# A change to a kernel

A Trainium2 kernel in raw Bass. Each change is traced through the code before it is run; then its result is given, and at the end why.

## The inputs

From the reference program:

~~~python
D_MODEL = 1024
BATCH = 1
SEQ = 256
DEPTH = 2
RET_HEADS = 4
RET_QK_DIM = 128
RET_V_DIM = 256
RET_CHUNK = 128
SB_HEADS = 8
SB_HEAD_DIM = 128
SB_BLOCK = 128
D_FF = 4 * D_MODEL
ROPE_BASE = 10000.0
NORM_EPS = 1e-6
GN_EPS = 1e-5
RET_QK = RET_HEADS * RET_QK_DIM
RET_V = RET_HEADS * RET_V_DIM
SB_W = SB_HEADS * SB_HEAD_DIM
IN_SIZES = (RET_QK, RET_QK, RET_V, RET_V, SB_W, SB_W, SB_W, D_MODEL, D_MODEL)
D_IN = RET_QK * 2 + RET_V * 2 + SB_W * 3 + D_MODEL * 2
DEPTH_2 = 1
D_MIX = D_MODEL
POOL_WINDOWS = (2, 4, 8, 16)
POOL_GROUPS = len(POOL_WINDOWS)
POOL_CH = 64
POOL_WIDTH = POOL_GROUPS * POOL_CH
MAX_WIN = max(POOL_WINDOWS)
HGRN_WIDTH = D_MIX - POOL_WIDTH
HGRN_HEAD_DIM = 128
HGRN_HEADS = HGRN_WIDTH // HGRN_HEAD_DIM
CHUNK = 64
D_FF_2 = 4 * D_MODEL
RMS_EPS = 1e-5
IN_WIDTH = POOL_WIDTH + 4 * HGRN_WIDTH
_drawn_inputs = setup_inputs
def setup_inputs(seed=0):
    out = dict(first_inputs(seed))
    for name, value in second_inputs(seed + 1).items():
        if name != "x":
            out[name + "_2"] = value
    return out
def setup_inputs(seed=0):
    import zlib
    import numpy as np
    out = dict(_drawn_inputs(seed))
    spreads = {}
    factors = {'hgrn_norm_g_2': 2.67}
    for name, (base, spread) in spreads.items():
        noise = np.random.default_rng([zlib.crc32(name.encode()), seed]).standard_normal(out[name].shape)
        drawn = base * np.exp(spread * noise) if base else spread * noise
        out[name] = __import__('jax').numpy.asarray(drawn.astype(out[name].dtype))
    for name, factor in factors.items():
        out[name] = (out[name] * factor).astype(out[name].dtype)
    return out
~~~

## The kernel

This version passes the check below. Parts that the changes do not touch are left out, as marked.

~~~python
import math
from contextlib import ExitStack
import numpy as np
import concourse.bass as bass
from concourse import mybir
F32 = mybir.dt.float32
F32R = mybir.dt.float32r
U32 = mybir.dt.uint32
U8 = mybir.dt.uint8
ALU = mybir.AluOpType
ACT = mybir.ActivationFunctionType
X_AXIS = mybir.AxisListType.X
P = 128
D = 1024
T = 256
TILES = T // P
KT = D // P
DEPTH = 2
HALF = 512
# ... lines 20 to 32 left out
NORM_EPS, RMS_EPS, GN_EPS = 1e-6, 1e-5, 1e-5
SLOTS = 4
AHEAD = 3
MIX_PIECES, MLP_PIECES, MIX2_PIECES = 44, 32, 17
LAYER_PIECES = MIX_PIECES + MLP_PIECES
FF_PAIRS = MLP_PIECES // 2
MIX_USES, MLP_USES, MIX2_USES = 36, FF_PAIRS, 13
LAYER_USES = MIX_USES + MLP_USES
ALL_PIECES = DEPTH * LAYER_PIECES + MIX2_PIECES - 1 + MLP_PIECES
ASIDE = "f1"
class Place:
    def __init__(self, fixed, *terms):
        self.fixed = fixed + sum(reg * stride for reg, stride in terms if isinstance(reg, int))
        self.terms = tuple(t for t in terms if not isinstance(t[0], int))
    def __add__(self, n):
        return Place(self.fixed + n, *self.terms)
    def slot(self, n):
        assert all(stride % n == 0 for _, stride in self.terms)
        return self.fixed % n
    def count(self, more=0, per=1):
        v = self.fixed // per + more
        for reg, stride in self.terms:
            v = reg * (stride // per) + v
        return v
# ... lines 57 to 70 left out
    before = (s < t).astype(f)
# ... lines 72 to 85 left out
def build(nc, x, w_in, p_ret, p_sb, w_out, w_up, w_down, g_mix, g_mlp, g_final, norm_mix_g_2, w_in_2, pool_w_2,
# ... lines 87 to 89 left out
    with ctx:
# ... lines 91 to 95 left out
        def place(name, shape, dtype, offset=None):
            size = int(np.prod(shape[1:])) * mybir.dt.size(dtype)
            if offset is None:
                offset = at[0]
                at[0] += -(-size // 32) * 32
            assert base + offset + size <= slab_base(nc, 0), name
            return nc.alloc_sbuf_tensor_at(name, shape, dtype, offset=base + offset)
        PIECE = 2048
        HALVES = slice(0, PIECE // 2), slice(PIECE // 2, PIECE)
        raw_at = at[0]
        raw = place("raw", [P, SLOTS, PIECE], F32)
        w_lo = place("w_lo", [P, SLOTS, PIECE], F32R, raw_at)
        w_hi = place("w_hi", [P, SLOTS, PIECE], F32R)
        xs = place("xs", [P, TILES, D], F32)
        hT = place("hT", [P, KT, 2 * T], F32R)
        gain = place("gain", [P, 2, D], F32)
        htok_at = at[0]
        htok = place("htok", [P, TILES, D], F32)
        gain_row_at = htok_at + D * 4
# ... lines 115 to 121 stand in the diff
        row_scale = place("row_scale", [P, 2], F32)
        row_bias = place("row_bias", [P, 2], F32)
        meansq = place("meansq", [P, 2], F32)
        rstd = place("rstd", [P, 2], F32)
        powers = place("powers", [P, 2], F32)
        rms_eps = place("rms_eps", [P, 1], F32)
        norm_eps = place("norm_eps", [P, 2], F32)
# ... lines 129 to 146 left out
        sbv = place("sbv", [P, TILES, D], F32)
# ... lines 148 to 168 left out
        squares = place("squares", [P, D], F32, squares_at)
        uT = place("uT", [P, 3, 2, 2 * T], F32R, u_at)
        us = place("us", [P, 2, T], F32, y_at)
        junk = place("junk", [P, 2, HALF], F32, y_at)
        usq = place("usq", [P, 2, T], F32, y_at + 2 * T * 4)
        wide = place("wide", [P, TILES, D], F32, squares_at)
        wide_sq = place("wide_sq", [P, TILES, D], F32, squares_at + TILES * D * 4)
# ... lines 176 to 203 left out
        LB_LOGIT, LB_EXP, LB, ONE_LESS, HNORM, PSCALE, LB_INV, LB_P = range(8)
        ps = ctx.enter_context(nc.psum_tensor("ps", [P, 8, HALF], F32))
        def sem(name):
            return ctx.enter_context(nc.semaphore(name))
        raw_in = [sem(f"raw_in{i}") for i in range(SLOTS)]
        hi_ready = sem("hi_ready")
        lo_ready = sem("lo_ready")
        piece_used = sem("piece_used")
        pair_act = sem("pair_act")
        pair_free = sem("pair_free")
        consts_in, decay_in, masks_in = sem("consts_in"), sem("decay_in"), sem("masks_in")
        x_in = [sem("x_in0"), sem("x_in1")]
        ident_in, row_in, row_spread, first_half = (sem(n) for n in ("ident_in", "row_in", "row_spread", "first_half"))
        gain_in = [sem("gain_in0"), sem("gain_in1")]
        small_set = sem("small_set")
        x_ready, row_gained = sem("x_ready"), sem("row_gained")
        sq_ready = sem("sq_ready")
        wide_ready, wide_sq_ready, wide_step = (sem(n) for n in ("wide_ready", "wide_sq_ready", "wide_step"))
        mean_ready = sem("mean_ready")
        rstd_ready, root_log, wide_bias, wide_log, wide_root = (
            sem(n) for n in ("rstd_ready", "root_log", "wide_bias", "wide_log", "wide_root"))
        h_ready = sem("h_ready")
        h_hi, h_lo, row_sq, row_mean, row_ready = (sem(n) for n in ("h_hi", "h_lo", "row_sq", "row_mean", "row_ready"))
        h_turned = sem("h_turned")
        out_full = sem("out_full")
        down_full = sem("down_full")
        z_full, z_masked, z_abs, sb_exp, softplus, log_beta, neg_log_rest = (
            sem(n) for n in ("z_full", "z_masked", "z_abs", "sb_exp", "softplus", "log_beta", "neg_log_rest"))
        after_full, log_weight, weight_exp, sb_out, sb_hi, sb_lo = (
            sem(n) for n in ("after_full", "log_weight", "weight_exp", "sb_out", "sb_hi", "sb_lo"))
        ret_summed, square_rounded = sem("ret_summed"), sem("square_rounded")
        rest_rounded, rest_split = sem("rest_rounded"), sem("rest_split")
        turned, rope_cos, rope_sin, rope_done = (sem(n) for n in ("turned", "rope_cos", "rope_sin", "rope_done"))
        v_summed, ret_scores, ret_decayed, ret_out, ret_squared, ret_var = (
            sem(n) for n in ("v_summed", "ret_scores", "ret_decayed", "ret_out", "ret_squared", "ret_var"))
        ret_log, ret_rstd, ret_normed, ret_gated, ret_hi, ret_lo = (
            sem(n) for n in ("ret_log", "ret_rstd", "ret_normed", "ret_gated", "ret_hi", "ret_lo"))
        gate_clamped, gate_exp, gate_soft, gate_max, gate_sig, gate_done = (
            sem(n) for n in ("gate_clamped", "gate_exp", "gate_soft", "gate_max", "gate_sig", "gate_done"))
        branch_a, branch_b, merged, merged_hi, merged_lo = (
            sem(n) for n in ("branch_a", "branch_b", "merged", "merged_hi", "merged_lo"))
        u_squared, u_hi, u_lo = (sem(n) for n in ("u_squared", "u_hi", "u_lo"))
        consts2_in, cols_in, pads_zero, pool_w_zero, pool_w_in = (
            sem(n) for n in ("consts2_in", "cols_in", "pads_zero", "pool_w_zero", "pool_w_in"))
        lb_step, pool_step, pool_full, pool_hi = (
            sem(n) for n in ("lb_step", "pool_step", "pool_full", "pool_hi"))
        f_clamped, f_exp, f_soft, f_sig, f_k, f_done, span_done = (
            sem(n) for n in ("f_clamped", "f_exp", "f_soft", "f_sig", "f_k", "f_done", "span_done"))
        silu_clamped, silu_exp, silu_soft, silu_sig, silu_done, g_scaled = (
            sem(n) for n in ("silu_clamped", "silu_exp", "silu_soft", "silu_sig", "silu_done", "g_scaled"))
        q_ready, k_even, k_odd, pairs_full, placed_dve, placed_act = (
            sem(n) for n in ("q_ready", "k_even", "k_odd", "pairs_full", "placed_dve", "placed_act"))
        o_full, o_copied, o_squared, o_mean, o_log, o_rstd, o_normed, o_gated, o_hi, y_lo = (
            sem(n) for n in ("o_full", "o_copied", "o_squared", "o_mean", "o_log", "o_rstd", "o_normed", "o_gated",
                             "o_hi", "y_lo"))
# ... lines 259 to 264 stand in the diff
                                           ("wout", 4))
                 for i in range(n)]
        MIXER[4:12] = [(name, i) for i in range(4) for name in ("sbq", "sbk")]
        assert len(MIXER) == MIX_PIECES
        def mixer_piece(k):
            return MIXER[k]
        def mixer_use(k):
            return sum(1 for name, i in MIXER[:k] if name not in ("sbv", "rv") or i % 2)
        def use_of(name, i, L):
            return Place(mixer_use(MIXER.index((name, i))), (L, LAYER_USES))
        BY_TILE = [(0, 0), (0, 1), (1, 0), (1, 1)]
# ... lines 276 to 296 left out
        def ring_piece(k):
            assert k != 1
            return Place(DEPTH * LAYER_PIECES + k - (k > 1))
# ... lines 300 to 348 left out
        def _(sp):
            def piece_in(piece, source):
                sp.wait_ge(piece_used, piece.count(1))
# ... lines 352 to 354 left out
            def gain_load(n, source, read=None):
                sp.wait_ge(*(read or (h_ready, n.count(1) * 4)))
                sp.dma_start(gain[:, n.slot(2), :], source.partition_broadcast(P)).then_inc(gain_in[n.slot(2)], 16)
# ... lines 358 to 386 left out
            for L in range(DEPTH):
                for k in range(MIX_PIECES):
# ... lines 389 to 426 left out
                    if k == 16 and L == 1:
                        sp.wait_ge(pool_w_zero, 1)
                        for g in range(len(WINDOWS)):
                            lo = 64 * (g % 2)
                            sp.dma_start(pool_w[lo:lo + 64, g // 2, lo:lo + 64], pool_w_2[0, g]).then_inc(pool_w_in, 16)
# ... lines 432 to 434 left out
            for k in range(MIX2_PIECES):
# ... lines 436 to 443 left out
                if k == 3:
                    sp.wait_ge(x_ready, 4 * 6)
                    sp.dma_start(counts_c[:, :, :], counts).then_inc(consts2_in, 16)
            mlp_loads(ring_piece(MIX2_PIECES), w_up_2[0], w_down_2[0])
            gain_load(Place(7), final_norm_g_2, (h_ready, 8 + 4 * 5))
            ot = out.rearrange("b (n p) d -> (b n) p d", p=P)
            for t in range(TILES):
                for c in range(2):
                    half = slice(c * HALF, (c + 1) * HALF)
                    if (t, c) == BY_TILE[-1]:
# ... lines 454 to 456 left out
                    sp.dma_start(ot[t][:, half], htok[:, t, half]).then_inc(out_sent, 16)
            sp.wait_ge(out_sent, 16 * 2 * TILES)
        @block.tensor
        def _(pe):
            def mm(o, lhsT, rhs, start, stop):
                return pe.matmul(o, lhsT, rhs, start=start, stop=stop)
            def split_ready(piece):
                pe.wait_ge(lo_ready, piece.count(1))
                s = piece.slot(SLOTS)
                return w_hi[:, s, :], w_lo[:, s, :]
            def across(piece, use, moving):
                pe.wait_ge(hi_ready, piece.count(1) * 2)
                pe.wait_ge(pair_free, use.count(1))
                s = piece.slot(SLOTS)
# ... lines 471 to 480 left out
                last.then_inc(piece_used, 1)
            def three(o, stationary, t, hi, lo, start, stop):
                a, b = stationary[:, t * P:(t + 1) * P], stationary[:, T + t * P:T + (t + 1) * P]
                mm(o, a, hi, start, False)
                mm(o, a, lo, False, False)
                return mm(o, b, hi, False, stop)
            def turn_tile(n, t, c):
                pe.wait_ge(h_ready, n.count(0) * 4 + (8 + 2 * t + c + 1))
                for k in range(4):
                    last = pe.transpose(ps[:, token_bank(t, c), k * P:(k + 1) * P],
                                        htok[:, t, c * HALF + k * P:c * HALF + (k + 1) * P], ident)
                last.then_inc(h_turned, 1)
            def hi_products(piece, use, t):
# ... lines 494 to 496 left out
                else:
                    pe.wait_ge(hi_ready, piece.count(1) * 2)
                    w = w_hi[:, piece.slot(SLOTS), :]
                if t == 0:
                    pe.wait_ge(pair_free, use.count(1))
                tokens = slice(t * P, (t + 1) * P)
# ... lines 503 to 508 left out
            def lo_products(piece, use):
# ... lines 510 to 512 left out
                else:
                    pe.wait_ge(lo_ready, piece.count(1))
                    w = w_lo[:, piece.slot(SLOTS), :]
# ... lines 516 to 519 left out
                last.then_inc(*((aside_used, 1) if piece is ASIDE else (piece_used, 1)))
            def across_by_token(n, pieces, use, between, after):
                turned_at = n.count(0) * 4
                pe.wait_ge(h_lo, turned_at + 2)
                hi_products(pieces[0], use, 0)
                between()
                hi_products(pieces[1], use + 1, 0)
                after()
                pe.wait_ge(h_lo, turned_at + 4)
# ... lines 529 to 534 stand in the diff
                    w = slice(k * D + c * HALF, k * D + (c + 1) * HALF)
                    last = three(ps[:, 4 + 2 * t + c, :], uT[:, slot, k, :], t, hi[:, w], lo[:, w],
                                 first and k == 0, last_one and k == 1)
                return last
            def down(piece, i, first, slot):
                pe.wait_ge(u_lo, i.count(1))
# ... lines 541 to 547 stand in the diff
                with pe.Fori(0, (FF_PAIRS - 4) // 2) as i:
                    here = Place(piece.fixed + 3, *piece.terms, (i, 4))
                    up = Place(use.fixed + 2, *use.terms, (i, 2))
                    for j in range(2):
                        across(here + 2 * j, up + j, hT)
                        down(here + (2 * j + 1), Place(1 + j, *stage, (i, 2)), False, (1 + j) % 2)
                across(piece + 27, use + 14, hT)
                across(piece + 28, use + 15, hT)
                for t in range(TILES):
                    for j, slot in enumerate((1, 0, 2)):
                        if t == 0:
                            pe.wait_ge(u_lo, Place(13 + j, *stage).count(1))
                        for c in range(2):
# ... lines 561 to 567 stand in the diff
                            last.then_inc(piece_used, 1)
            def out_products(piece, i, t, moving):
                hi, lo = split_ready(piece)
                for k in range(4):
                    w = slice(k * HALF, (k + 1) * HALF)
                    last = three(ps[:, 4 + 2 * t + i % 2, :], moving[:, 4 * (i // 2) + k, :], t, hi[:, w], lo[:, w],
                                 i < 2 and k == 0, i >= 2 and k == 3)
                return last
            def out_piece(piece, i, moving=hT):
                for t in range(TILES):
                    last = out_products(piece, i, t, moving)
                last.then_inc(piece_used, 1)
            def out_by_token(n, piece, moving=hT):
# ... lines 581 to 583 left out
                out_products(piece, 2, 1, moving).then_inc(piece_used, 1)
                turn_tile(n, 0, 1)
                out_products(piece + 1, 3, 1, moving).then_inc(piece_used, 1)
# ... lines 587 to 591 left out
            for c in range(2):
                mm(ps[:, 2 + c, :], ones_row[0:1, :], gain_row[0:1, c * HALF:(c + 1) * HALF], True, True).then_inc(row_spread, 1)
# ... lines 594 to 597 left out
            for L in range(DEPTH):
# ... lines 599 to 603 left out
                def stage(name, i):
# ... lines 605 to 611 left out
                    elif name == "sb_after":
# ... lines 613 to 616 left out
                        for j in range(2):
                            bank = ps[:, 6 + j, :]
                            hi, lo = rest_hi[:, j, :], rest_lo[:, j, :]
                            mm(bank[:, 0:CAUSAL], later, hi, True, False)
                            mm(bank[:, 0:CAUSAL], later, lo, False, False)
                            mm(bank[:, P:T], ones, hi[:, T:CAUSAL], False, False)
                            last = mm(bank[:, P:T], ones, lo[:, T:CAUSAL], False, True)
# ... lines 624 to 654 left out
                for k in range(MIX_PIECES):
# ... lines 656 to 658 left out
                    if kind in ("sbv", "rv"):
                        def products(j, t, half):
                            hi, lo = split_ready(piece + j)
# ... lines 662 to 719 left out
            first, use0 = DEPTH * LAYER_PIECES, DEPTH * LAYER_USES
# ... lines 721 to 724 left out
            def joined(piece, use, between):
                hi, lo = split_ready(piece)
# ... lines 727 to 736 left out
                last.then_inc(piece_used, 1)
# ... lines 738 to 770 left out
            def slot(n):
                for kind, i in PAIR_SLOTS.get(n, ()):
                    if kind == "out":
                        pe.wait_ge(placed_act, CROSS - MASKED + 1)
                        for r in range(DIAGS):
                            for j in range(2):
                                h = 2 * r + j
                                o, c = ps[:, 4 + r, j * T:(j + 1) * T], slice(h * P, (h + 1) * P)
# ... lines 779 to 794 left out
            for k in range(MIX2_PIECES):
                kind, i = mixer2_piece(k)
                piece, use = k != 1 and ring_piece(k), Place(use0 + k)
                if kind == "v":
                    hi, lo = split_ready(piece)
                    pe.wait_ge(pair_free, use.count(1))
                    for t in range(TILES):
                        if t == 1:
                            slot(2 * k)
                        for kk in range(KT):
                            w = slice(kk * 256, (kk + 1) * 256)
                            last = three(ps[:, 2 * use.slot(2) + t, 0:256], hT[:, kk, :], t, hi[:, w], lo[:, w],
                                         kk == 0, kk == KT - 1)
                    last.then_inc(piece_used, 1)
                elif kind == "wout":
                    if i < 2:
                        pe.wait_ge(y_lo, 3)
                        out_piece(piece, i, yT)
                    elif i == 2:
                        pe.wait_ge(y_lo, 5)
                        out_by_token(Place(5), piece, yT)
# ... lines 816 to 822 stand in the diff
                s = piece.slot(SLOTS)
                act.wait_ge(raw_in[s], piece.count(1, SLOTS) * 16)
                for half in HALVES:
                    act.activation(w_hi[:, s, half], raw[:, s, half], ACT.Copy).then_inc(hi_ready, 1)
            def carry_cross(piece, use):
                if piece is ASIDE:
                    act.wait_ge(aside_used, 1)
                else:
                    act.wait_ge(piece_used, piece.count(SLOTS + 1))
                b = 2 * use.slot(2)
                act.activation(carry[:, use.slot(2), :, :], ps[:, b:b + 2, T:2 * T], ACT.Copy).then_inc(pair_act, 1)
            def square_sum(n, m, t, c):
                act.wait_ge(x_ready, n.count(0) * 4 + (2 * t + c + 1))
                half = slice(c * HALF, (c + 1) * HALF)
                if t:
                    act.wait_ge(sq_ready, m.count(0) * 4 + c + 1)
                act.activation(junk[:, c, :], xs[:, t, half], ACT.Square, scale=D ** -0.5,
                               accum_out=sumsq[:, 2 * t + c:2 * t + c + 1]).then_inc(sq_ready, 1)
            def inverse_root(n, t, bias):
                c = slice(t, t + 1)
                act.activation(rstd[:, c], sumsq[:, 2 * t + 1:2 * t + 2], ACT.Ln, bias=bias).then_inc(root_log, 1)
                act.wait_ge(root_log, 2 * n + t + 1)
                act.activation(rstd[:, c], rstd[:, c], ACT.Exp, scale=-0.5).then_inc(rstd_ready, 1)
            def norm_root(n, m, t):
                act.wait_ge(sq_ready, m.count(0) * 4 + 2 * (t + 1))
                act.wait_ge(mean_ready, m.count(0) * 2 + (t + 1))
                inverse_root(n, t, meansq[:, t:t + 1])
            def first_root(t):
                act.wait_ge(x_ready, 2 * (t + 1))
                if t:
                    act.wait_ge(sq_ready, 2)
                act.activation(junk[:, :, :].rearrange("p a b -> p (a b)"), xs[:, t, :], ACT.Square, scale=D ** -0.5,
                               accum_out=sumsq[:, 2 * t + 1:2 * t + 2]).then_inc(sq_ready, 2)
                act.wait_ge(sq_ready, 2 * (t + 1))
# ... lines 857 to 862 left out
            def mlp(n, h, stage, piece, use, more, aside=False):
                for t, c in BY_TILE:
                    turned_hi(h, t, c)
                convert(piece + 2)
                for t in range(TILES):
                    act.wait_ge(x_ready, n.count(1) * 4)
                    act.activation(squares[:, :], xs[:, t, :], ACT.Square, scale=D ** -0.5,
                                   accum_out=row_sumsq[:, t:t + 1]).then_inc(row_sq, 1)
                    if t == 0:
                        act.wait_ge(row_sq, stage.count(0) * 2 + 1)
                carry_cross(piece, use)
                convert(piece + 3)
                carry_cross(piece + 1, use + 1)
                convert(piece + 4)
                convert(piece + 5)
                with act.Fori(0, (FF_PAIRS - 4) // 2) as i:
                    here, u = Place(piece.fixed + 3, *piece.terms, (i, 4)), Place(use.fixed + 2, *use.terms, (i, 2))
                    for j in range(2):
                        carry_cross(here + 2 * j, u + j)
                        convert(here + (2 * j + 3))
                        convert(here + (2 * j + 4))
                if aside:
                    act.wait_ge(aside_in, 16)
                    act.activation(aside_hi[:, HALVES[0]], aside_raw[:, HALVES[0]], ACT.Copy)
                    act.activation(aside_hi[:, HALVES[1]], aside_raw[:, HALVES[1]], ACT.Copy).then_inc(aside_hi_ready, 1)
                carry_cross(piece + 27, use + 14)
                convert(piece + 30)
                convert(piece + 31)
                carry_cross(piece + 28, use + 15)
                if more:
                    convert(piece + 32)
            act.preload_act_table_set("natural_log_exp_and_others")
            act.wait_ge(small_set, 6)
            for L in range(DEPTH):
# ... lines 897 to 920 left out
                def stage(name, i):
                    pair, head = Place(i, (L, SB_H // 2)), Place(i, (L, RET_H))
                    if name == "sb_scores":
                        act.wait_ge(z_abs, pair.count(1))
                        act.activation(soft[:, :, :], soft[:, :, :], ACT.Exp).then_inc(sb_exp, 1)
                        act.wait_ge(sb_exp, pair.count(1))
                        act.activation(soft[:, :, :], soft[:, :, :], ACT.Ln, bias=1.0).then_inc(softplus, 1)
# ... lines 928 to 930 left out
                    elif name == "sb_after":
                        act.wait_ge(log_weight, pair.count(1))
                        act.activation(wts[:, :, :], logw[:, :, :], ACT.Exp).then_inc(weight_exp, 1)
# ... lines 934 to 989 left out
            first, use0 = DEPTH * LAYER_PIECES, DEPTH * LAYER_USES
            def wide_square(t, c):
                q = slice(c * HALF, (c + 1) * HALF)
                act.wait_ge(wide_ready, 2 * t + c + 1)
                act.activation(wide_sq[:, t, q], wide[:, t, q], ACT.Square, scale=D ** -0.5,
                               accum_out=wide_sums[:, 2 * t + c:2 * t + c + 1]).then_inc(wide_sq_ready, 1)
# ... lines 996 to 1042 left out
            def forget_bound(i):
                act.wait_ge(f_k, 2 * (i + 1))
                for h in (2 * i, 2 * i + 1):
                    act.activation(hz[:, :, h, :], hz[:, :, h, :], ACT.Identity, scale=hcol[:, ONE_LESS, h:h + 1],
                                   bias=hcol[:, LB, h:h + 1]).then_inc(f_done, 1)
            def silu(n):
                act.wait_ge(silu_clamped, n + 1)
                act.activation(htmp[:, :, :], htmp[:, :, :], ACT.Exp, scale=-1.0).then_inc(silu_exp, 1)
                act.wait_ge(silu_exp, n + 1)
                act.activation(htmp[:, :, :], htmp[:, :, :], ACT.Ln, bias=1.0).then_inc(silu_soft, 1)
                act.wait_ge(silu_soft, n + 1)
                act.activation(htmp[:, :, :], htmp[:, :, :], ACT.Exp, scale=-1.0).then_inc(silu_sig, 1)
            def gate_scale(i):
                act.wait_ge(silu_done, DIAGS + i + 1)
                for h in (2 * i, 2 * i + 1):
                    act.activation(hg[:, h, :], hg[:, h, :], ACT.Copy, scale=hcol[:, HNORM, h:h + 1]).then_inc(g_scaled, 1)
# ... lines 1059 to 1073 left out
            def put(n):
# ... lines 1075 to 1083 left out
                for t in range(TILES):
                    for b in range(CHUNK // m):
                        rows, later = (slice(2 * m * b + m * n, 2 * m * b + m * n + m) for n in (t, 1 - t))
                        last = act.activation(st[rows, t, :, later], o[rows, :, t, m * b:m * (b + 1)], ACT.Copy)
                last.then_inc(placed_act, 1)
            def scale_rows(r):
                act.wait_ge(o_mean, r + 1)
                v = o_scale[:, 2 * r:2 * r + 2, :]
                act.activation(v, ps[:, 4 + r, :].rearrange("p (h t) -> p h t", h=2), ACT.Ln, scale=T / P,
                               bias=rms_eps[:, 0:1]).then_inc(o_log, 1)
                act.wait_ge(o_log, r + 1)
                act.activation(v, v, ACT.Exp, scale=-0.5).then_inc(o_rstd, 1)
# ... lines 1096 to 1098 left out
            for k in range(MIX2_PIECES):
                kind, i = mixer2_piece(k)
                piece, use = ASIDE if k == 1 else ring_piece(k), Place(use0 + k)
                h2 = slice(2 * i, 2 * i + 2)
# ... lines 1103 to 1109 left out
                if k == 11:
                    for r in range(DIAGS):
                        act.wait_ge(o_full, r + 1)
                        o = ps[:, 4 + r, :].rearrange("p (h t) -> p h t", h=2)
                        act.activation(o_square[:, 2 * r:2 * r + 2, :], o, ACT.Square).then_inc(o_squared, 1)
# ... lines 1115 to 1126 left out
                if k < MIX2_PIECES - 1:
                    convert(ring_piece(k + AHEAD))
# ... lines 1129 to 1136 left out
                if k == 11:
                    act.wait_ge(pool_full, 1)
                    act.wait_ge(cols_in, 64)
                    for b in range(2):
                        act.activation(yT[:, b, 0:T], ps[:, 7, b * T:(b + 1) * T], ACT.Copy,
                                       scale=hcol[:, PSCALE, b:b + 1]).then_inc(pool_hi, 1)
# ... lines 1143 to 1149 left out
                if kind == "q":
                    carry_keys(i)
                if k == 7:
                    carry_keys(3)
                if k == 8:
                    carry_keys(5)
                if k == 12:
# ... lines 1157 to 1167 stand in the diff
        def _(pool):
            def means(m, eps):
                for t in range(TILES):
                    pool.wait_ge(sq_ready, m.count(0) * 4 + 2 * t + 1)
                    pool.tensor_scalar(meansq[:, t:t + 1], sumsq[:, 2 * t:2 * t + 1], eps, None,
                                       ALU.add).then_inc(mean_ready, 1)
            def mlp(stage, eps):
                for t in range(TILES):
                    c = slice(t, t + 1)
                    pool.wait_ge(row_sq, stage.count(0) * 2 + (t + 1))
                    pool.tensor_tensor(row_sumsq[:, c], row_sumsq[:, c], eps, ALU.add).then_inc(row_mean, 1)
                    pool.wait_ge(row_mean, stage.count(0) * 2 + (t + 1))
                    pool.tensor_tensor(row_scale[:, c], row_sumsq[:, c], powers[:, 1:2], ALU.pow).then_inc(row_ready, 1)
# ... lines 1181 to 1183 left out
            pool.memset(rms_eps[:, :], RMS_EPS).then_inc(small_set, 1)
            pool.memset(gn_eps[:, :], GN_EPS).then_inc(small_set, 1)
            pool.memset(norm_eps[:, 0:1], NORM_EPS).then_inc(small_set, 1)
            pool.memset(norm_eps[:, 1:2], RMS_EPS).then_inc(small_set, 1)
            pool.memset(ones_row[0:1, :], 1.0).then_inc(small_set, 1)
            pool.wait_ge(small_set, 7)
            pool.sem_inc(piece_used, SLOTS)
# ... lines 1191 to 1193 left out
            pool.sem_inc(row_gained, 4)
            pool.sem_inc(mean_ready, 2)
            for L in range(DEPTH):
                if L:
                    means(Place(L), NORM_EPS)
                else:
                    for t in range(TILES):
                        pool.wait_ge(x_in[t], 16)
                        pool.sem_inc(x_ready, 2)
                for k in range(MIX_PIECES):
                    kind, i = mixer_piece(k)
                    if k == 20 and L == 1:
# ... lines 1206 to 1209 left out
                        pool.tensor_tensor(hcol[:, LB_P, :], lbs[1], hcol[:, LB_INV, :], ALU.mult).then_inc(lb_step, 1)
# ... lines 1211 to 1213 left out
                        pool.tensor_scalar(lbs[3], lbs[2], -1.0, 1.0, ALU.mult, ALU.add).then_inc(lb_step, 1)
                    done = gate_at(kind, i) - 1 if kind in GATES else -1
                    if 0 <= done < RET_H:
                        pool.wait_ge(gate_sig, Place(done, (L, 12)).count(1))
                        g = gr[:, 2 * done:2 * done + 2, :]
                        pool.tensor_tensor(g, g, gtmp[done % 2][:, :, :], ALU.mult).then_inc(gate_done, 1)
                    for name, i in stages(k):
                        pair = Place(i, (L, SB_H // 2))
                        if name == "ret_out":
                            head = Place(i, (L, RET_H))
                            pool.wait_ge(ret_squared, head.count(1))
                            pool.tensor_tensor(rsq[:, 0, :], rsq[:, 0, :], rsq[:, 1, :], ALU.add).then_inc(ret_summed, 1)
                        elif name == "rotate":
# ... lines 1227 to 1229 left out
                            pool.tensor_tensor(v, v, rope_c[:, 0:1, :].to_broadcast([P, RET_H, T]),
                                               ALU.mult).then_inc(rope_cos, 1)
                mlp(Place(0, (L, 1)), norm_eps[:, 0:1])
            first = DEPTH * LAYER_PIECES
            for t in range(TILES):
                c = slice(t, t + 1)
                pool.wait_ge(sq_ready, 8 + 2 * t + 1)
                pool.tensor_scalar(row_bias[:, c], sumsq[:, 2 * t:2 * t + 1], NORM_EPS, RMS_EPS,
                                   ALU.add, ALU.mult).then_inc(wide_step, 1)
                pool.wait_ge(wide_sq_ready, 2 * t + 1)
                pool.wait_ge(wide_step, 2 * t + 1)
                pool.tensor_tensor(row_bias[:, c], row_bias[:, c], wide_sums[:, 2 * t:2 * t + 1],
                                   ALU.add).then_inc(wide_step, 1)
                pool.wait_ge(sq_ready, 8 + 2 * (t + 1))
                pool.tensor_scalar(meansq[:, c], sumsq[:, 2 * t:2 * t + 1], sumsq[:, 2 * t + 1:2 * t + 2], NORM_EPS,
                                   ALU.add, ALU.add).then_inc(mean_ready, 1)
                pool.wait_ge(mean_ready, 4 + (t + 1))
                pool.tensor_tensor(rstd[:, c], meansq[:, c], powers[:, 0:1], ALU.pow).then_inc(rstd_ready, 1)
# ... lines 1248 to 1254 stand in the diff
                s = piece.slot(SLOTS)
                for n in halves:
                    half = HALVES[n]
                    dve.wait_ge(hi_ready, piece.count(0) * 2 + (n + 1))
                    last = dve.tensor_tensor(w_lo[:, s, half], raw[:, s, half], w_hi[:, s, half].bitcast(F32),
                                             ALU.subtract)
                if n:
                    last.then_inc(lo_ready, 1)
            def split_lo(o, hi, value):
                return dve.tensor_tensor(o, value, hi.bitcast(F32), ALU.subtract)
            def add_cross(use, o):
                dve.wait_ge(pair_act, use.count(1))
                b = 2 * use.slot(2)
                dve.tensor_tensor(o, ps[:, b:b + 2, 0:T], carry[:, use.slot(2), :, :], ALU.add).then_inc(pair_free, 1)
            def quarter(t, c):
                return slice(c * HALF, (c + 1) * HALF)
            def gained(n, h, m, t, c):
                q = quarter(t, c)
                dve.wait_ge(x_ready, n.count(0) * 4 + (2 * t + c + 1))
                dve.wait_ge(gain_in[h.slot(2)], h.count(1, 2) * 16)
                dve.tensor_tensor(htok[:, t, q], xs[:, t, q], gain[:, h.slot(2), q], ALU.mult).then_inc(row_gained, 1)
            def norm_rows(m, t, quarters=(0, 1)):
                dve.wait_ge(rstd_ready, m.count(0) * 2 + (t + 1))
                for c in quarters:
                    q = quarter(t, c)
                    dve.wait_ge(row_gained, m.count(0) * 4 + (2 * t + c + 1))
                    dve.tensor_scalar(htok[:, t, q], htok[:, t, q], rstd[:, t:t + 1], None, ALU.mult).then_inc(h_ready, 1)
# ... lines 1282 to 1285 left out
            def down_sum(n, h, stage, piece, t, c):
                q = quarter(t, c)
                if t == 0 and c == 0:
                    dve.wait_ge(row_ready, stage.count(1) * 2)
                if (t, c) == (1, 1):
                    dve.wait_ge(piece_used, (piece + 31).count(SLOTS + 1))
                else:
                    dve.wait_ge(down_full, h.count(0, 2) * 3 + (2 * t + c + 1))
                dve.scalar_tensor_tensor(out=xs[:, t, q], in0=ps[:, 4 + 2 * t + c, :], scalar=row_scale[:, t:t + 1],
                                         in1=xs[:, t, q], op0=ALU.mult, op1=ALU.add).then_inc(x_ready, 1)
            def mlp(n, h, stage, piece, use, more, aside=False):
                def out_row(t, c):
# ... lines 1298 to 1300 left out
                    else:
                        dve.wait_ge(piece_used, (piece + (c - 2)).count(SLOTS + 1))
                    dve.tensor_tensor(xs[:, t, q], ps[:, 4 + 2 * t + c, :], xs[:, t, q], ALU.add).then_inc(x_ready, 1)
                    dve.wait_ge(x_ready, n.count(0) * 4 + (2 * t + c + 1))
                    dve.wait_ge(gain_in[n.slot(2)], n.count(1, 2) * 16)
                    dve.tensor_tensor(htok[:, t, q], xs[:, t, q], gain[:, n.slot(2), q], ALU.mult).then_inc(h_ready, 1)
# ... lines 1307 to 1316 left out
                def up(piece, use, i, slot, before=True, ahead=True):
# ... lines 1318 to 1321 left out
                    dve.tensor_tensor(us[:, :, :], ps[:, b:b + 2, 0:T], carry[:, use.slot(2), :, :],
                                      ALU.add).then_inc(pair_free, 1)
                    dve.wait_ge(pair_free, use.count(3))
                    dve.scalar_tensor_tensor(out=usq[:, :, :], in0=us[:, :, :], scalar=0.0, in1=us[:, :, :],
                                             op0=ALU.max, op1=ALU.mult).then_inc(u_squared, 1)
# ... lines 1327 to 1329 left out
                    dve.tensor_copy(uT[:, slot, :, 0:T], usq[:, :, :]).then_inc(u_hi, 1)
                    dve.wait_ge(u_hi, i.count(1))
                    split_lo(uT[:, slot, :, T:2 * T], uT[:, slot, :, 0:T], usq[:, :, :]).then_inc(u_lo, 1)
                count = lambda i, *more: Place(i, *((reg, stride * FF_PAIRS) for reg, stride in stage.terms), *more) \
                    + stage.fixed * FF_PAIRS
# ... lines 1335 to 1354 left out
            for L in range(DEPTH):
                mixer_norm, here = Place(0, (L, 2)), Place(0, (L, LAYER_PIECES))
                before = (Place(1), Place(1), Place(0), Place(MIX_PIECES))
                def first_rows(t):
                    dve.wait_ge(x_ready, 2 * t + 2)
                    dve.wait_ge(rstd_ready, t + 1)
                    for c in range(2):
                        q = quarter(t, c)
                        dve.wait_ge(row_spread, c + 1)
                        dve.scalar_tensor_tensor(out=htok[:, t, q], in0=xs[:, t, q], scalar=rstd[:, t:t + 1],
                                                 in1=ps[:, 2 + c, :], op0=ALU.mult, op1=ALU.mult).then_inc(h_ready, 1)
# ... lines 1366 to 1390 left out
                def stage(name, i):
# ... lines 1392 to 1537 left out
            first, use0 = DEPTH * LAYER_PIECES, DEPTH * LAYER_USES
# ... lines 1539 to 1666 left out
            def window(j):
# ... lines 1668 to 1674 left out
                dve.tensor_tensor(pads[:, j + 1, b, PAD:], pads[:, j, b, PAD:], pads[:, j, b, PAD - w:PAD + T - w],
                                  ALU.add).then_inc(pool_step, 1)
            def pool_means():
                dve.wait_ge(pool_step, 4)
                for g in range(len(WINDOWS)):
                    rows = slice(64 * (g % 2), 64 * (g % 2) + 64)
                    dve.tensor_tensor(pmix[rows, g // 2, :], pads[rows, g + 1, g // 2, PAD:],
                                      counts_c[rows, g // 2, :], ALU.mult).then_inc(pool_step, 1)
# ... lines 1683 to 1685 left out
            def normed(r):
# ... lines 1687 to 1689 left out
                dve.tensor_tensor(v, v, o_scale[:, 2 * r:2 * r + 2, :], ALU.mult).then_inc(o_normed, 1)
            def gated(r):
# ... lines 1692 to 1696 left out
                dve.tensor_tensor(o[:, :, P:T], v[:, :, P:T][:, :, ::-1], hg[:, hs, P:T][:, :, ::-1],
                                  ALU.mult).then_inc(o_gated, 1)
# ... lines 1699 to 1702 left out
            for k in range(MIX2_PIECES):
# ... lines 1704 to 1743 left out
                if k < MIX2_PIECES - 2:
                    convert(ring_piece(k + AHEAD))
# ... lines 1746 to 1771 left out
                if k == 11:
                    dve.wait_ge(pool_hi, 2)
                    for b in range(2):
                        dve.scalar_tensor_tensor(out=yT[:, b, T:2 * T], in0=ps[:, 7, b * T:(b + 1) * T],
                                                 scalar=hcol[:, PSCALE, b:b + 1], in1=yT[:, b, 0:T].bitcast(F32),
                                                 op0=ALU.mult, op1=ALU.subtract).then_inc(y_lo, 1)
# ... lines 1778 to 1782 left out
                    silu_out(DIAGS + 1, hg[:, h2, :])
                    gated(1)
                if k == 12:
                    silu_out(DIAGS + 2, hg[:, h2, :])
                    gated_lo(1)
                    gated(2)
                    gated_lo(2)
# ... lines 1790 to 1800 stand in the diff
        "pool_w_2", "pool_scale_2", "hgrn_lb_logits_2", "hgrn_norm_g_2", "w_out_2", "norm_mlp_g_2", "w_up_2",
        "w_down_2", "final_norm_g_2"]
def kernel(**inputs):
    import concourse.bacc as _bacc
    from concourse.bass_utils import run_bass_kernel_spmd as _run
    nc = _bacc.Bacc("TRN2", target_bir_lowering=False, num_devices=1)
    arrays, args = {}, []
    for name, a in [(n, np.ascontiguousarray(inputs[n])) for n in _INS] + list(constants().items()):
        arrays[f"in_{name}_dram"] = a
        args.append(nc.dram_tensor(f"in_{name}_dram", a.shape, mybir.dt.from_np(a.dtype), kind="ExternalInput").ap())
    args.append(nc.dram_tensor("out_0_dram", (1, T, D), F32, kind="ExternalOutput").ap())
    build(nc, *args)
    return _run(nc, [arrays], core_ids=[0]).results[0]["out_0_dram"]
~~~

## The check

Each version is built for the chip and then run in the instruction-level simulator with its race detector on. The run must end, and the outputs must be finite and agree with the reference within bounds. A version can fail by a data race, a semaphore race, a deadlock, NaN or inf, wrong values, a read of memory that it has not written, or a refusal by the build. The simulator fills memory that was never written with NaN and refuses most reads of bytes that still belong to an earlier tile.

## Change 1, to the kernel above

~~~diff
--- before.py
+++ after.py
@@ -115,7 +115,7 @@
         carry = place("carry", [P, 2, 2, T], F32)
         gain_row = place("gain_row", [P, D], F32, gain_row_at)
         ones_row = place("ones_row", [P, P], F32, gain_row_at + D * 4)
-        sumsq = place("sumsq", [P, 4], F32)
+        sumsq = place("sumsq", [P, 5], F32)
         wide_sums = place("wide_sums", [P, 4], F32)
         wide_scale = place("wide_scale", [P, 2], F32)
         row_sumsq = place("row_sumsq", [P, 2], F32)
@@ -259,6 +259,7 @@
         aside_in, aside_hi_ready, aside_lo_ready, aside_used = (
             sem(n) for n in ("aside_in", "aside_hi_ready", "aside_lo_ready", "aside_used"))
         last_row, out_sent = sem("last_row"), sem("out_sent")
+        quarter_full, quarter_sq = sem("quarter_full"), sem("quarter_sq")
         block = ctx.enter_context(nc.Block())
         MIXER = [(name, i) for name, n in (("sbv", 4), ("sbq", 4), ("sbk", 4), ("rq", 2), ("rk", 2),
                                            ("rv", 4), ("rg", 4), ("ga", 4), ("gb", 4), ("psb", 4), ("pret", 4),
@@ -529,6 +530,17 @@
                 for j in range(2):
                     hi_products(pieces[j], use + j, 1)
                     lo_products(pieces[j], use + j)
+            def last_quarters(piece, slot):
+                hi, lo = split_ready(piece)
+                for n in range(2):
+                    columns = slice(n * T, (n + 1) * T)
+                    for k in range(2):
+                        w = slice(k * D + HALF + n * T, k * D + HALF + (n + 1) * T)
+                        last = three(ps[:, 0, 0:T] if n else ps[:, 7, columns], uT[:, slot, k, :], 1, hi[:, w], lo[:, w],
+                                     n == 1 and k == 0, k == 1)
+                    if n == 0:
+                        last.then_inc(quarter_full, 1)
+                return last
             def down_products(piece, slot, t, c, first, last_one):
                 hi, lo = split_ready(piece)
                 for k in range(2):
@@ -541,7 +553,7 @@
                 for t, c in BY_TILE:
                     last = down_products(piece, slot, t, c, first, False)
                 last.then_inc(piece_used, 1)
-            def mlp(n, stage, piece, use, then=None):
+            def mlp(n, stage, piece, use, then=None, quarters=False):
                 turn_tile(n, 1, 0)
                 across_by_token(n, (piece, piece + 1), use, lambda: turn_tile(n, 1, 1), lambda: None)
                 down(piece + 2, Place(0, *stage), True, 0)
@@ -561,7 +573,10 @@
                             if then and (t, j, c) == (1, 2, 0):
                                 turn_tile(then, 0, 0)
                                 turn_tile(then, 0, 1)
-                            last = down_products(piece + (29 + j), slot, t, c, False, j == 2)
+                            if quarters and (t, j, c) == (1, 2, 1):
+                                last = last_quarters(piece + (29 + j), slot)
+                            else:
+                                last = down_products(piece + (29 + j), slot, t, c, False, j == 2)
                             if j == 2 and (t, c) != BY_TILE[-1]:
                                 last.then_inc(down_full, 1)
                         if t == 1:
@@ -816,7 +831,7 @@
                 elif k > 1:
                     joined(piece, use, lambda: slot(2 * k))
                 slot(2 * k + 1)
-            mlp(Place(5), ((1, DEPTH * FF_PAIRS),), ring_piece(MIX2_PIECES), Place(use0 + MIX2_USES))
+            mlp(Place(5), ((1, DEPTH * FF_PAIRS),), ring_piece(MIX2_PIECES), Place(use0 + MIX2_USES), quarters=True)
         @block.scalar
         def _(act):
             def convert(piece):
@@ -1157,11 +1172,22 @@
                     round_rows(1)
                     round_rows(2)
             mlp(Place(6), Place(5), Place(2), ring_piece(MIX2_PIECES), Place(use0 + MIX2_USES), False)
-            for t, c in BY_TILE:
+            for t, c in BY_TILE[:-1]:
                 square_sum(Place(7), Place(3), t, c)
                 if c:
                     norm_root(2, Place(3), t)
-            act.wait_ge(row_gained, 3 * 4 + 4)
+            for n in range(2):
+                columns = slice(HALF + n * T, HALF + (n + 1) * T)
+                act.wait_ge(x_ready, 7 * 4 + 4 + n)
+                act.wait_ge(sq_ready, 3 * 4 + 2)
+                act.activation(junk[:, 1, n * T:(n + 1) * T], xs[:, 1, columns], ACT.Square, scale=D ** -0.5,
+                               accum_out=sumsq[:, 3 + n:4 + n]).then_inc(quarter_sq, 1)
+            act.wait_ge(quarter_sq, 2)
+            act.wait_ge(mean_ready, 3 * 2 + 2)
+            act.activation(rstd[:, 1:2], sumsq[:, 4:5], ACT.Ln, bias=meansq[:, 1:2]).then_inc(root_log, 1)
+            act.wait_ge(root_log, 2 * 2 + 2)
+            act.activation(rstd[:, 1:2], rstd[:, 1:2], ACT.Exp, scale=-0.5).then_inc(rstd_ready, 1)
+            act.wait_ge(row_gained, 3 * 4 + 5)
             act.wait_ge(rstd_ready, 3 * 2 + 2)
             act.activation(htok[:, 1, HALF:D], htok[:, 1, HALF:D], ACT.Copy, scale=rstd[:, 1:2]).then_inc(last_row, 1)
         @block.gpsimd
@@ -1248,7 +1274,12 @@
             pool.wait_ge(wide_sq_ready, 4)
             pool.memset(pads[:, :, :, 0:PAD], 0.0).then_inc(pads_zero, 1)
             mlp(Place(2), norm_eps[:, 1:2])
-            means(Place(3), RMS_EPS)
+            pool.wait_ge(sq_ready, 3 * 4 + 1)
+            pool.tensor_scalar(meansq[:, 0:1], sumsq[:, 0:1], RMS_EPS, None, ALU.add).then_inc(mean_ready, 1)
+            pool.wait_ge(sq_ready, 3 * 4 + 3)
+            pool.wait_ge(quarter_sq, 1)
+            pool.tensor_scalar(meansq[:, 1:2], sumsq[:, 2:3], sumsq[:, 3:4], RMS_EPS, ALU.add,
+                               ALU.add).then_inc(mean_ready, 1)
         @block.vector
         def _(dve):
             def convert(piece, halves=(0, 1)):
@@ -1790,11 +1821,25 @@
             dve.wait_ge(x_ready, 4 * 6)
             mlp(Place(6), Place(5), Place(2), ring_piece(MIX2_PIECES), Place(use0 + MIX2_USES), False)
             last_mlp = (Place(6), Place(5), Place(2), ring_piece(MIX2_PIECES))
-            for t in range(TILES):
-                for c in range(2):
-                    down_sum(*last_mlp, t, c)
-                    gained(Place(7), Place(7), Place(3), t, c)
-                norm_rows(Place(3), t, (0,) if t else (0, 1))
+            for t, c in BY_TILE[:-1]:
+                down_sum(*last_mlp, t, c)
+                gained(Place(7), Place(7), Place(3), t, c)
+                if t == 0 and c == 1:
+                    norm_rows(Place(3), 0)
+            for n in range(2):
+                columns = slice(HALF + n * T, D)
+                if n == 0:
+                    dve.wait_ge(quarter_full, 1)
+                else:
+                    dve.wait_ge(x_ready, 7 * 4 + 4)
+                    dve.wait_ge(piece_used, (ring_piece(MIX2_PIECES) + 31).count(SLOTS + 1))
+                dve.scalar_tensor_tensor(out=xs[:, 1, columns], in0=ps[:, 0, 0:T] if n else ps[:, 7, :],
+                                         scalar=row_scale[:, 1:2], in1=xs[:, 1, columns], op0=ALU.mult,
+                                         op1=ALU.add).then_inc(x_ready, 1)
+            dve.wait_ge(x_ready, 7 * 4 + 5)
+            dve.tensor_tensor(htok[:, 1, HALF:D], xs[:, 1, HALF:D], gain[:, 1, HALF:D],
+                              ALU.mult).then_inc(row_gained, 2)
+            norm_rows(Place(3), 1, (0,))
 def slab_base(nc, size):
     return nc.sbuf_base - size
 _INS = ["x", "w_in", "p_ret", "p_sb", "w_out", "w_up", "w_down", "g_mix", "g_mlp", "g_final", "norm_mix_g_2", "w_in_2",
~~~

### Trace

1. The hunks in order.
   - `sumsq` goes from 4 to 5 columns.
   - Semaphores `quarter_full` and `quarter_sq` are new.
   - PE gets `last_quarters`: columns 0:256 go to bank 7, columns 256:512 go to bank 0.
   - `mlp` gets the flag `quarters` and uses it at (t, j, c) = (1, 2, 1); only the final call passes True.
   - ACT takes the squares of row tile 1's last half in two quarters and writes its root out in line; the `row_gained` wait is 17.
   - Pool's `means(Place(3), ...)` is unrolled, and the second mean has two summands.
   - DVE's final loop is rewritten: three `down_sum`/`gained` pairs, then two adds into `xs`, one product with `gain`, and `norm_rows` of the left half.

2. Space. `place` rounds up to 32 bytes: 16 bytes took 32 and 20 bytes take 32, so no later offset moves. The printed semaphore declarations come to about 135, below the 256 on the core, of which some are reserved.

3. Does `last_quarters` compute the right columns? For c = 1 the old weights were `k * D + 512 : k * D + 1024`. For n = 0 they are now `k*1024+512 : +768` into `ps[:, 7, 0:256]`, for n = 1 `k*1024+768 : +1024` into `ps[:, 0, 0:256]`. The stationary is the same `uT[:, slot, k, :]` with t = 1. Output and moving widths are both 256. All products of the old call are present.

4. Start flags. For n = 0, `n == 1 and k == 0` is False both times, so bank 7 keeps adding to the earlier pieces. For n = 1, k = 0 starts bank 0, clearing the bits of that bank only, and k = 1 adds. Bank 7's right half therefore keeps the sum up to piece 30, and bank 0 holds piece 31's part.

5. Does DVE add each part once? n = 0 has `columns = slice(512, 1024)` and `in0 = ps[:, 7, :]`, 512 wide: the left quarter complete, the right quarter partial. n = 1 has `slice(768, 1024)` with `ps[:, 0, 0:T]`, 256 wide: the missing part. Both scale by `row_scale[:, 1:2]`, so the right quarter is xs + s·(partial + rest), as required. The overlapping slice looks like an error at first and is the intended completion.

6. The right half of bank 7 is read without a matmul with stop over it. Is that refused? The Trainium skill's PSUM page says a synchronised read in the middle of a group is allowed, and that the last flag acts as a plain write. In the passing code `sb_after` opens columns `0:CAUSAL` with stop False and stops only `P:T`, so an unstopped region is not new here.

7. Is bank 0 free when PE starts it? The last pair uses use0 + 13 + 15 = 104 + 28 = 132, slot 0, banks 0 and 1. ACT reads it in `carry_cross` and increments `pair_act`; DVE reads it in `up`, then produces `uT` and increments `u_lo`. PE waits `u_lo` ≥ `Place(15, (1, 32)).count(1)` = 48 at t = 0, j = 2, before the quarters at t = 1. That value comes after DVE's read, and the printed `up` puts that read ahead through `pair_free`, `u_squared` and `u_hi`. The lines in `up` waiting for `pair_act` are left out, but `carry` is read there, so the ACT result must already precede it.

8. Bank conflicts at the end. DVE reads bank 7 after `quarter_full` ≥ 1, put on the last matmul of n = 0. The PSUM page says MATMULs complete in program order, so earlier bank 7 writes are done too. PE then writes only bank 0. DVE reads bank 0 after `piece_used` for piece 31, whose increment sits on the last matmul returned. No two engines share a bank there.

9. `x_ready`. The MLP's rows end at 28. Three `down_sum` calls give 29, 30, 31; the adds give 32 and 33. DVE's second add waits 32, which covers its re-read of `xs[:, 1, 768:]`. The gain product waits 33. ACT waits 32 and 33; at 32 it reads 512:768 while DVE rewrites 768:1024 only. Disjoint bytes.

10. `sq_ready` and `junk`. From 12, the three calls give 13, 14, 15. The quarter squares write `junk[:, 1, ...]`, last written by (0, 1), and wait for 14. The two quarters write disjoint halves and different accumulators, `sumsq[:, 3:4]` and `sumsq[:, 4:5]`.

11. Pool. Mean 0 waits 13; mean 1 waits `sq_ready` ≥ 15 and `quarter_sq` ≥ 1. The first `quarter_sq` increment belongs to n = 0, ACT's queue being strict FIFO, so `sumsq[:, 3:4]` is written. A pointer scalar plus an immediate is the same form as in the wide stage's `meansq`. `mean_ready` runs 2, 4, 6, then 7 and 8; ACT waits 7 in `norm_root` and 8 in the new code.

12. Root. ACT waits `quarter_sq` ≥ 2, then takes `Ln` of `sumsq[:, 4:5]` with bias sum2 + sum3 + eps: all 1024 columns counted once. `root_log` is 5 after t = 0 and 6 here, the awaited value. `rstd_ready` goes 7, 8, matching `3 * 2 + 2`.

13. `row_gained`. 13, 14, 15 from `gained`, then +2 gives 17, equal to ACT's `3 * 4 + 5`. A wait left at 16 would also have held, since the increment is a single one. `norm_rows(Place(3), 1, (0,))` waits 15. ACT scales `htok[:, 1, 512:1024]`, DVE the other half.

14. `gain[:, 1, HALF:D]` has no wait of its own. `Place(7).slot(2)` is 1, and DVE's earlier `gained` calls waited that `gain_in` value. `row_scale` was covered by the `row_ready` wait in the first `down_sum`.

15. Deadlock. DVE's `norm_rows` for t = 0 needs rstd 7, which needs Pool's mean 7 and ACT's two squares; neither needs later DVE work. PE's quarters wait only on `lo_ready` and `u_lo`. ACT's tail needs DVE's adds, whose own waits on other engines are for PE only. DVE's left half normalisation comes after the gain product that ACT awaits. No cycle. `h_ready` is still incremented in the same order three times, so SP's output waits keep their meaning.

16. Weighing. The riskiest access is the new write of bank 0, closed by the wait on `u_lo` for `Place(13 + j, *stage)`; next comes the read of bank 7 behind `quarter_full`. Every count matches and the sum is algebraically the old one. The forecast is a pass, with a small remainder for lines not printed.

Verdict before the run: it passes the check (chance of passing: 91 in 100).

### Result

The version passed the check. It also gave the right result on a Trainium2 chip.

## Why change 1 passed

A near version failed with a data race:

~~~text
PsumBankConflict: PSUM bank conflict (core 0): DVE READ(ps) and the earlier PE WRITE(ps) both use PSUM bank 7, partitions 0-31, and nothing orders them: the earlier instruction is PE instruction #6508 and engine DVE is only synchronized with PE instructions through #6502.
Prior Instruction I-6216 :  PE Matmult out=[dt.float32@ps_set+3840:[[4096, 128], [1, 256]]] in=[dt.float32r@w_hi_51_set+7936:[[8192, 128], [1, 256]], dt.float32r@uT_100_set+2944:[[3072, 128], [1, 128]]] start_tensor_calc=False stop_tensor_calc=True tile_size=(128, 128) tile_position=(0, 0)  update:S[piece_used]++1
[cut]
~~~

From that version to this one:

~~~diff
--- before.py
+++ after.py
@@ -537,5 +537,6 @@
                     for k in range(2):
                         w = slice(k * D + HALF + n * T, k * D + HALF + (n + 1) * T)
-                        last = three(ps[:, 7, columns], uT[:, slot, k, :], 1, hi[:, w], lo[:, w], False, n == k == 1)
+                        last = three(ps[:, 0, 0:T] if n else ps[:, 7, columns], uT[:, slot, k, :], 1, hi[:, w], lo[:, w],
+                                     n == 1 and k == 0, k == 1)
                     if n == 0:
                         last.then_inc(quarter_full, 1)
@@ -1827,11 +1828,13 @@
                     norm_rows(Place(3), 0)
             for n in range(2):
-                columns = slice(HALF + n * T, HALF + (n + 1) * T)
+                columns = slice(HALF + n * T, D)
                 if n == 0:
                     dve.wait_ge(quarter_full, 1)
                 else:
+                    dve.wait_ge(x_ready, 7 * 4 + 4)
                     dve.wait_ge(piece_used, (ring_piece(MIX2_PIECES) + 31).count(SLOTS + 1))
-                dve.scalar_tensor_tensor(out=xs[:, 1, columns], in0=ps[:, 7, n * T:(n + 1) * T], scalar=row_scale[:, 1:2],
-                                         in1=xs[:, 1, columns], op0=ALU.mult, op1=ALU.add).then_inc(x_ready, 1)
+                dve.scalar_tensor_tensor(out=xs[:, 1, columns], in0=ps[:, 0, 0:T] if n else ps[:, 7, :],
+                                         scalar=row_scale[:, 1:2], in1=xs[:, 1, columns], op0=ALU.mult,
+                                         op1=ALU.add).then_inc(x_ready, 1)
             dve.wait_ge(x_ready, 7 * 4 + 5)
             dve.tensor_tensor(htok[:, 1, HALF:D], xs[:, 1, HALF:D], gain[:, 1, HALF:D],
~~~

The likeliest break is overlapping the last product with its evacuation. DVE starts on `quarter_full` while PE still has six matmuls to issue for piece 31.

In the near version those six also wrote bank 7. The message's output offset 3840 is 7·512 + 256, the right quarter. DVE was synchronized only through #6502, and the write named is #6508, six later: two `k` steps of three matmuls. The DVE read is likely the `n == 0` one of `ps[:, 7, 0:256]`. The columns are disjoint, but the rule goes by bank: the PSUM page says accesses by two engines to one bank × quadrant collide even at disjoint columns, and the message reports the same conflict.

`ps[:, 0, 0:T] if n else ps[:, 7, columns]` sends the later matmuls to bank 0, so bank 7 is quiet once `quarter_full` fires. Bank 0 starts its own group with `n == 1 and k == 0`. DVE adds bank 7's partial right quarter in the first pass (`columns = slice(HALF + n * T, D)`) and bank 0's remainder in the second, after `x_ready` 32 and `piece_used`. Bank 0's former contents were consumed before `u_lo` reached 48, which PE awaits.

The trace in hindsight. The forecast was right. Steps 3 to 5 establish the split sum, and step 8 decides the case: bank 7 is finished at `quarter_full` and PE then writes only bank 0. Step 7 leaned partly on left-out lines of `up`, and step 15's remark on SP's output waits on left-out lines too. The pass settles for the checker the doubt of step 6, reading the right half of bank 7 without a matmul with stop over it, and the chip run gave the right result as well.

To carry over. When a change lets DVE read a PSUM result before PE has finished the surrounding products, compare banks, not columns: every matmul after the signalled one that nothing orders after DVE's read must go to another bank (or quadrant), and a sum split over two banks must be added exactly once from each.
